# Tail of the expert stage: how the final norm, gain scaling and residual share the PSUM banks among PE, ScalarE and VectorE

A Trainium2 kernel in raw Bass, reviewed for correctness before it was run.

## The reference

~~~python
import jax, jax.numpy as jnp
from jax import lax
import numpy as np
D_MODEL = 1024
BATCH = 1
SEQ = 512
DEPTH = 1
DEC_BATCH = 8
DEC_SEQ = 1
PAST_LEN = 4096
PAGE_SIZE = 128
MIX = D_MODEL
RET_WIDTH = MIX // 2
RET_HEADS = 4
RET_DK = RET_WIDTH // RET_HEADS
RET_DV = RET_WIDTH // RET_HEADS
RET_CHUNK = 128
CONV_WIDTH = MIX - RET_WIDTH
CONV_K = 3
IN_COLS = 4 * RET_WIDTH + 3 * CONV_WIDTH
ROPE_BASE = 10000.0
PEER_HEADS = 8
PEER_NKEYS = 128
PEER_NEXPERTS = PEER_NKEYS * PEER_NKEYS
PEER_DKEY = 256
PEER_HALF = PEER_DKEY // 2
PEER_TOPK = 16
PEER_BLOCK = 128
N_MOD = 6
EPS = 1e-6
kernel_name = "hybrid_retention_shortconv_peer_step"
def rms_norm(x, g):
    xf = x.astype(jnp.float32)
    y = xf * lax.rsqrt(jnp.mean(xf * xf, axis=-1, keepdims=True) + EPS)
    return (y * g.astype(jnp.float32)).astype(x.dtype)
def modulate(x, shift, scale):
    return x * (1 + scale[:, None, :]) + shift[:, None, :]
def rotary(x, pos):
    half = x.shape[-1] // 2
    freqs = ROPE_BASE ** (-jnp.arange(half, dtype=jnp.float32) / half)
    ang = pos.astype(jnp.float32)[:, None] * freqs[None, :]
    cos = jnp.cos(ang)[None, :, None, :]
    sin = jnp.sin(ang)[None, :, None, :]
    x1, x2 = x[..., :half], x[..., half:]
    return jnp.concatenate([x1 * cos - x2 * sin, x1 * sin + x2 * cos], axis=-1)
def retention_log_decay():
    return jnp.log(1.0 - 2.0 ** (-5.0 - jnp.arange(RET_HEADS, dtype=jnp.float32)))
def retention_chunk(q, k, v, S0):
    L = q.shape[1]
    lg = retention_log_decay()
    idx = jnp.arange(L, dtype=jnp.float32)
    rel = idx[:, None] - idx[None, :]
    decay = jnp.where(rel[None] >= 0, jnp.exp(lg[:, None, None] * jnp.maximum(rel, 0.0)[None]), 0.0)
    scores = jnp.einsum('blhd,bmhd->bhlm', q, k) * decay[None]
    inner = jnp.einsum('bhlm,bmhe->blhe', scores, v)
    cross_decay = jnp.exp(lg[None, :] * (idx[:, None] + 1.0))
    cross = jnp.einsum('blhd,bhde->blhe', q, S0) * cross_decay[None, :, :, None]
    k_decay = jnp.exp(lg[None, :] * (L - 1.0 - idx[:, None]))
    S_new = jnp.exp(lg * L)[None, :, None, None] * S0 + jnp.einsum(
        'blhd,blhe->bhde', k * k_decay[None, :, :, None], v)
    return inner + cross, S_new
def retention_scan(q, k, v, S0):
    B, S, H, _ = q.shape
    C = RET_CHUNK if S % RET_CHUNK == 0 else S
    n = S // C
    def to_chunks(a):
        return a.reshape(B, n, C, H, a.shape[-1]).transpose(1, 0, 2, 3, 4)
    def step(Sc, blk):
        qc, kc, vc = blk
        o, Sn = retention_chunk(qc, kc, vc, Sc)
        return Sn, o
    S_fin, o = lax.scan(step, S0, (to_chunks(q), to_chunks(k), to_chunks(v)))
    o = o.transpose(1, 0, 2, 3, 4).reshape(B, S, H, v.shape[-1])
    return o, S_fin
def retention_group(q, k, v, g, S0, pos):
    B, S, _ = q.shape
    qf = rotary(q.astype(jnp.float32).reshape(B, S, RET_HEADS, RET_DK), pos)
    kf = rotary(k.astype(jnp.float32).reshape(B, S, RET_HEADS, RET_DK), pos) * (RET_DK ** -0.5)
    vf = v.astype(jnp.float32).reshape(B, S, RET_HEADS, RET_DV)
    o, S_new = retention_scan(qf, kf, vf, S0.astype(jnp.float32))
    mu = jnp.mean(o, axis=-1, keepdims=True)
    var = jnp.mean(jnp.square(o - mu), axis=-1, keepdims=True)
    o = ((o - mu) * lax.rsqrt(var + EPS)).reshape(B, S, RET_WIDTH)
    out = (jax.nn.silu(g.astype(jnp.float32)) * o).astype(q.dtype)
    return out, S_new
def short_conv_group(bg, cg, xv, conv_w, conv_b, buf):
    S = xv.shape[1]
    u = cg * xv
    ext = jnp.concatenate([buf.astype(u.dtype), u], axis=1)
    y = conv_b[None, None, :]
    for j in range(CONV_K):
        y = y + ext[:, j:j + S, :] * conv_w[j][None, None, :]
    return bg * y, ext[:, -(CONV_K - 1):, :]
def peer_ffn(h, w_q, sub_keys, u_tab, v_tab):
    B, S, D = h.shape
    t = h.reshape(B * S, D)
    T = t.shape[0]
    n_blocks = -(-T // PEER_BLOCK)
    pad = n_blocks * PEER_BLOCK - T
    t = jnp.pad(t, ((0, pad), (0, 0))).reshape(n_blocks, PEER_BLOCK, D)
    keys_f = sub_keys.astype(jnp.float32)
    def block(xb):
        P = xb.shape[0]
        q = jnp.einsum('pd,dk->pk', xb, w_q).astype(jnp.float32).reshape(P, PEER_HEADS, 2, PEER_HALF)
        s = jnp.einsum('phcd,hcnd->phcn', q, keys_f)
        s1, i1 = lax.top_k(s[:, :, 0], PEER_TOPK)
        s2, i2 = lax.top_k(s[:, :, 1], PEER_TOPK)
        cand = (s1[..., :, None] + s2[..., None, :]).reshape(P, PEER_HEADS, PEER_TOPK * PEER_TOPK)
        cidx = (i1[..., :, None] * PEER_NKEYS + i2[..., None, :]).reshape(P, PEER_HEADS, PEER_TOPK * PEER_TOPK)
        top_s, top_pos = lax.top_k(cand, PEER_TOPK)
        eidx = jnp.take_along_axis(cidx, top_pos, axis=-1).reshape(P, PEER_HEADS * PEER_TOPK)
        gate = jax.nn.softmax(top_s, axis=-1).reshape(P, PEER_HEADS * PEER_TOPK)
        u = u_tab[eidx]
        a = jax.nn.gelu(jnp.einsum('pd,ped->pe', xb, u))
        coef = gate.astype(xb.dtype) * a
        return jnp.einsum('pe,ped->pd', coef, v_tab[eidx])
    out = lax.map(block, t)
    return out.reshape(n_blocks * PEER_BLOCK, D)[:T].reshape(B, S, D)
def layer(x, c, pos, S0, buf, w_ada, b_ada, g_pre1, g_post1, g_pre2, g_post2,
          w_in, w_out, conv_w, conv_b, w_q, sub_keys, u_tab, v_tab):
    mod = jnp.einsum('bd,de->be', jax.nn.silu(c), w_ada) + b_ada[None, :]
    sh1, sc1, gt1, sh2, sc2, gt2 = jnp.split(mod, N_MOD, axis=-1)
    h = modulate(rms_norm(x, g_pre1), sh1, sc1)
    proj = jnp.einsum('bsd,dc->bsc', h, w_in)
    cuts = [RET_WIDTH, 2 * RET_WIDTH, 3 * RET_WIDTH, 4 * RET_WIDTH,
            4 * RET_WIDTH + CONV_WIDTH, 4 * RET_WIDTH + 2 * CONV_WIDTH]
    q, k, v, g, bg, cg, xv = jnp.split(proj, cuts, axis=-1)
    r_out, S_new = retention_group(q, k, v, g, S0, pos)
    c_out, buf_new = short_conv_group(bg, cg, xv, conv_w, conv_b, buf)
    m = jnp.einsum('bsc,cd->bsd', jnp.concatenate([r_out, c_out], axis=-1), w_out)
    x = x + gt1[:, None, :] * rms_norm(m, g_post1)
    h = modulate(rms_norm(x, g_pre2), sh2, sc2)
    f = peer_ffn(h, w_q, sub_keys, u_tab, v_tab)
    x = x + gt2[:, None, :] * rms_norm(f, g_post2)
    return x, S_new, buf_new
def setup_inputs(seed: int = 0) -> dict:
    key = jax.random.key(seed)
    ks = jax.random.split(key, 24)
    f32 = jnp.float32
    nrm = lambda k, shape, s: jax.random.normal(k, shape, f32) * s
    D = D_MODEL
    return {
        "x_prompt": nrm(ks[0], (BATCH, SEQ, D), 1.0),
        "x_sample": nrm(ks[1], (DEC_BATCH, DEC_SEQ, D), 1.0),
        "c_prompt": nrm(ks[2], (BATCH, D), 1.0),
        "c_sample": nrm(ks[3], (DEC_BATCH, D), 1.0),
        "state_ret": nrm(ks[4], (DEPTH, DEC_BATCH, RET_HEADS, RET_DK, RET_DV), 0.5),
        "cache_conv": nrm(ks[5], (DEPTH, DEC_BATCH, CONV_K - 1, CONV_WIDTH), 1.0),
        "w_ada": nrm(ks[6], (DEPTH, D, N_MOD * D), 0.5 * D ** -0.5),
        "b_ada": nrm(ks[7], (DEPTH, N_MOD * D), 0.01),
        "g_pre1": 1.0 + nrm(ks[8], (DEPTH, D), 0.05),
        "g_post1": 1.0 + nrm(ks[9], (DEPTH, D), 0.05),
        "g_pre2": 1.0 + nrm(ks[10], (DEPTH, D), 0.05),
        "g_post2": 1.0 + nrm(ks[11], (DEPTH, D), 0.05),
        "w_in": nrm(ks[12], (DEPTH, D, IN_COLS), D ** -0.5),
        "w_out": nrm(ks[13], (DEPTH, MIX, D), MIX ** -0.5),
        "conv_w": nrm(ks[14], (DEPTH, CONV_K, CONV_WIDTH), CONV_K ** -0.5),
        "conv_b": nrm(ks[15], (DEPTH, CONV_WIDTH), 0.01),
        "w_q": nrm(ks[16], (DEPTH, D, PEER_HEADS * PEER_DKEY), D ** -0.5),
        "sub_keys": nrm(ks[17], (DEPTH, PEER_HEADS, 2, PEER_NKEYS, PEER_HALF), PEER_HALF ** -0.5),
        "u_tab": nrm(ks[18], (DEPTH, PEER_NEXPERTS, D), D ** -0.5),
        "v_tab": nrm(ks[19], (DEPTH, PEER_NEXPERTS, D), PEER_HEADS ** -0.5),
    }
def reference(x_prompt, x_sample, c_prompt, c_sample, state_ret, cache_conv,
              w_ada, b_ada, g_pre1, g_post1, g_pre2, g_post2,
              w_in, w_out, conv_w, conv_b, w_q, sub_keys, u_tab, v_tab):
    pos_p = jnp.arange(SEQ, dtype=jnp.int32)
    pos_s = PAST_LEN + jnp.arange(DEC_SEQ, dtype=jnp.int32)
    xp, xs = x_prompt, x_sample
    rp_list, cp_list, rs_list, cs_list = [], [], [], []
    for l in range(DEPTH):
        params = (w_ada[l], b_ada[l], g_pre1[l], g_post1[l], g_pre2[l], g_post2[l],
                  w_in[l], w_out[l], conv_w[l], conv_b[l], w_q[l], sub_keys[l], u_tab[l], v_tab[l])
        S0_p = jnp.zeros((BATCH, RET_HEADS, RET_DK, RET_DV), jnp.float32)
        buf_p = jnp.zeros((BATCH, CONV_K - 1, CONV_WIDTH), xp.dtype)
        xp, Sp, bp = layer(xp, c_prompt, pos_p, S0_p, buf_p, *params)
        xs, Ss, bs = layer(xs, c_sample, pos_s, state_ret[l], cache_conv[l], *params)
        rp_list.append(Sp)
        cp_list.append(bp)
        rs_list.append(Ss)
        cs_list.append(bs)
    ret_state_prompt = jnp.stack(rp_list, axis=0)
    conv_cache_prompt = jnp.stack(cp_list, axis=0)
    ret_state_sample = jnp.stack(rs_list, axis=0)
    conv_cache_sample = jnp.stack(cs_list, axis=0)
    return (xp, xs, ret_state_prompt, conv_cache_prompt, ret_state_sample, conv_cache_sample)
_drawn_inputs = setup_inputs
def setup_inputs(seed=0):
    import zlib
    import numpy as np
    out = dict(_drawn_inputs(seed))
    spreads = {}
    factors = {'g_post2': 3.875, 'conv_b': 3.468}
    for name, (base, spread) in spreads.items():
        noise = np.random.default_rng([zlib.crc32(name.encode()), seed]).standard_normal(out[name].shape)
        drawn = base * np.exp(spread * noise) if base else spread * noise
        out[name] = __import__('jax').numpy.asarray(drawn.astype(out[name].dtype))
    for name, factor in factors.items():
        out[name] = (out[name] * factor).astype(out[name].dtype)
    return out
~~~

## The kernel before

This version failed with a data race:

~~~text
PsumBankConflict: PSUM bank conflict (core 0): Activation READ(ps) and the earlier DVE READ(ps) both use PSUM bank 0, partitions 0-31, and nothing orders them: the earlier instruction is DVE instruction #2112 and engine Activation is only synchronized with DVE instructions through #2109. Two engines may not access one 2048-byte PSUM bank within the same 32-partition quadrant at the same time, reads included and whether or not their bytes overlap (here partitions 0-127 on DVE and 0-127 on Activation): the bank is one single-ported RAM per partition and the hardware does not arbitrate. On trn2 the NEFF runs to completion and NRT reports TRAINIUM_NC_ERROR_TYPE_PSUM_COLLISION (NRT_EXEC_COMPLETED_WITH_ERR, code 1004), a colliding read can return corrupted data and a colliding Activation or DVE write is mostly dropped; measured for every pairing of a PE write, an Activation read or write and a DVE read or write in one block, clean across quadrants and across banks. Order the two with a semaphore wait, or put them on different banks. (neuron-cc's scheduler fences such pairs, in a pass concourse does not run; Tile serializes the accesses to each PSUM bank.)
Prior Instruction I-22515 : DVE TensorCopy wait:S[f_mm]>=1 out=[dt.float32@h_set:[[4160, 128], [1, 448]]] in=[dt.float32@ps_set:[[4096, 128], [1, 448]]]  update:S[f_ok]++1
[cut]
~~~

Parts that the change does not touch are left out, as marked.

~~~python
from contextlib import ExitStack
import numpy as np
import concourse.bass as bass
from concourse import mybir
F32 = mybir.dt.float32
F32R = mybir.dt.float32r
U32 = mybir.dt.uint32
ALU = mybir.AluOpType
ACT = mybir.ActivationFunctionType
AX = mybir.AxisListType
P = 128
D = 1024
KD = D // P
SEQ = 512
NS = 8
T = SEQ + NS
TH = T // 2
RH = 4
CHUNKS = SEQ // P
CK = 3
PAST = 4096
EPS = 1e-6
WC = 256
WB = WC // P
NSLOT = 3
PH = 8
NK = 128
TOPK = 16
HK = PH * TOPK
TT = 112
TILES = -(-T // TT)
ND = (TILES - 1) * TT
TG = T - ND
CH = TT // 4
NCH = ND // CH
GB = 4
NGRP = NK // GB
AHEAD = NK
SCATTERED = 2
CLEARS = 16
LOWEST = -3.0e38
ADA, WIN, WOUT, WQ = "ada", "in", "out", "q"
ADA_AT = [part * KD // WB for part in (0, 2, 5, 6)]
# ... lines 44 to 52 left out
def build(nc, xT, cT, w_ada, b_ada, gains, w_in, w_out, w_q, keysT, utab, vtab, s0, conv_s, conv_w,
# ... lines 54 to 56 left out
    with outer:
        def sb(stack, name, shape, dt=F32, side="left"):
            return stack.enter_context(nc.sbuf_tensor(name, shape, dt, side=side))
        def sem(name):
            return outer.enter_context(nc.semaphore(name))
# ... lines 62 to 70 left out
        ps = outer.enter_context(nc.psum_tensor("ps", [P, 8, 512], F32))
# ... lines 72 to 75 left out
        def residual(note, await_step, m, slot, x_ok):
            rs_of_samples = rs[:, SEQ:T].unsqueeze(1).to_broadcast([P, KD, NS])
            await_step(note(nc.vector.tensor_tensor(tsm[:], m[:, :, SEQ:T], rs_of_samples, ALU.mult)))
            await_step(note(nc.vector.tensor_tensor(tsm[:], tsm[:], co[:, slot, :, 1:1 + NS], ALU.mult)))
            nc.vector.tensor_tensor(x[:, :, SEQ:T], x[:, :, SEQ:T], tsm[:], ALU.add)
            scaled = []
# ... lines 82 to 103 left out
def mixer_stage(nc, sem, sb, pair, halves, residual, on_chip, hh, hl, qp, io, w_dram):
# ... lines 105 to 107 left out
    with stack:
# ... lines 109 to 194 left out
        RING = 3
        SUMS = 3
# ... lines 197 to 202 left out
        SPLIT_ROWS = ROWS_1 + 2 * RH
# ... lines 204 to 219 left out
        N_IN, V_AT = 14, 4
        IN_AT = ROWS_1
        HEADS_AT = IN_AT + N_IN
        OUT_AT = HEADS_AT + 2 * RH
        Q_AT = OUT_AT + D // WC
        MIXED = 1 + KD
        SECOND = MIXED + RH
        ADA_BANKS = (((0, 1), 2, 0), ((7,), 7, WC), ((0,), 2, 0))
        def ada_part(n):
            return 0 if n < ROWS_1 else 1 if n < ROWS_2 else 2
        with nc.Block() as block:
# ... lines 231 to 272 left out
            def _(pe):
# ... lines 274 to 324 left out
                def norm_sums(k, ready, count):
# ... lines 326 to 329 left out
                    if k == KD - 1:
                        last.then_inc(ss_mm, 1)
                def blocks(n_loads, each_k=None, turns=range(KD), behind=None):
                    for n in range(n_loads):
                        s = parts()
# ... lines 335 to 467 left out
            def _(act):
# ... lines 469 to 478 left out
                def high(i):
                    n = split[i]
                    act.wait_ge(w_slot[n % NSLOT], 16 * (n // NSLOT + 1))
                    if i >= 2:
                        act.wait_ge(*used[i - 2])
                    nc.scalar.activation(wh[:, i % 2], wr[:, n % NSLOT], ACT.Copy).then_inc(wh_ok, 1)
                def root(n):
                    act.wait_ge(ms_ok, n)
                    nc.scalar.activation(rs[:], rs[:], ACT.Sqrt).then_inc(rt_ok, 1)
                def high_h(n, shift):
                    base = (n - 1) * (1 + KD)
                    act.wait_ge(hk_ok, base + 1)
                    nc.scalar.activation(hh[:, :, SEQ:T], tsm[:], ACT.Copy).then_inc(hh_ok, 1)
                    for k in range(KD):
                        act.wait_ge(hk_ok, base + k + 2)
# ... lines 494 to 497 left out
                act.wait_ge(silu_c, 1)
                nc.scalar.activation(cp[:, :, 0:1 + NS], cs[:], ACT.Copy).then_inc(chi_ok, 1)
                high(0)
                act.wait_ge(in_x, 16)
# ... lines 502 to 510 left out
                for i in range(N_IN):
                    if i + 1 < N_IN:
                        high(IN_AT + i + 1)
                    if i == V_AT + 1:
                        act.wait_ge(v_mm, 2)
                        nc.scalar.activation(vt[:], ps[:, 0:CHUNKS, :], ACT.Copy).then_inc(v_ok, 1)
                        nc.scalar.activation(vs[:], ps[:, CHUNKS, :], ACT.Copy).then_inc(v_ok, 1)
                    if V_AT + 2 <= i < V_AT + 4:
                        if i == V_AT + 2:
# ... lines 520 to 530 left out
                act.wait_ge(conv_ok, RH)
                nc.scalar.activation(hh[:, RH:KD], mix[:, RH:KD], ACT.Copy).then_inc(hc_ok, 1)
                high(HEADS_AT + 1)
                act.wait_ge(in_misc, 16 * 5)
                for hd in range(RH):
# ... lines 536 to 538 left out
                    for c in range(CHUNKS):
                        nc.scalar.activation(kd[:, c, :], ps[:, 4, c * P:(c + 1) * P], ACT.Copy,
                                             scale=kde[:, hd, c:c + 1]).then_inc(kd_ok, 1)
                    copy_rows(1)
                    if hd < RH - 1:
                        high(HEADS_AT + 2 * hd + 2)
                    act.wait_ge(o_mm, hd + 1)
                    nc.scalar.activation(qk[:, 1, hd, 0:SEQ], ps[:, 5, :], ACT.Copy).then_inc(o_ok, 1)
                    act.wait_ge(st_mm, hd + 1)
                    nc.scalar.activation(so[:, hd, :], ps[:, 6, 0:P], ACT.Copy).then_inc(st_ok, 1)
                    copy_rows(1)
                    if hd < RH - 1:
# ... lines 551 to 553 left out
                nc.scalar.activation(qk[:, 1, :, SEQ:T], ps[:, 2, 0:RH * NS].rearrange("p (h b) -> p h b", h=RH),
                                     ACT.Copy).then_inc(o_ok, 1)
                def high_rows(hd):
                    act.wait_ge(ret_ok, hd + 1)
                    nc.scalar.activation(hh[:, hd], mix[:, hd], ACT.Copy).then_inc(hh_ok, 1)
                for hd in range(RH):
                    if hd:
# ... lines 561 to 565 left out
                    act.wait_ge(ve_ok, hd + 1)
                    nc.scalar.activation(t2, t2, ACT.Sqrt).then_inc(sd_ok, 1)
                    if hd < RH - 1:
                        copy_rows(1)
# ... lines 570 to 590 left out
                for b in range(2 * PH):
                    if b % WB == 0 and Q_AT + b // WB + 1 < len(split):
                        high(Q_AT + b // WB + 1)
                    act.wait_ge(proj_mm, Q2 + b + 1)
                    nc.scalar.activation(halves(qp[:, b, :]), pair((Q2 + b) % RING), ACT.Copy).then_inc(qp_ok, 1)
                act.wait_ge(qp_ok, 2 * PH)
            @block.gpsimd
            def _(pool):
# ... lines 599 to 605 left out
                for hd in range(RH):
                    nc.gpsimd.tensor_scalar(state[:, :, hd, :], state[:, :, hd, :], 1.0 - 2.0 ** (-5 - hd),
                                            None, ALU.mult).then_inc(s0_ok, 1)
                pool.wait_ge(u_ok, RH)
                pool.wait_ge(in_misc, 16 * 5)
# ... lines 611 to 624 left out
            def _(dve):
# ... lines 626 to 660 left out
                def modulated(n, slot, shift, first_high):
# ... lines 662 to 666 left out
                    for k in range(KD + 2):
                        if k < KD:
                            nc.vector.scalar_tensor_tensor(h[:, k, 0:SEQ], x[:, k, 0:SEQ], co[:, slot, k, 0:1],
                                                           rs[:, 0:SEQ], ALU.mult, ALU.mult).then_inc(hk_ok, 1)
                        if k == 1:
                            dve.wait_ge(hh_ok, first_high + 1)
# ... lines 673 to 696 left out
                for i in range(N_IN):
# ... lines 698 to 725 left out
                    if i >= V_AT + 8:
                        dve.wait_ge(u_ok, RH)
                        for j in range(CK):
                            for b in range(WB * (i - V_AT - 8), WB * (i - V_AT - 7)):
                                y = mix[:, RH + b, :]
                                for tap, out in ((ext[:, b, j:j + SEQ], y[:, 0:SEQ]), (exs[:, b, j, :], y[:, SEQ:T])):
                                    if j == 0:
                                        last = nc.vector.tensor_scalar(out, tap, cw[:, b, 0:1], cw[:, b, CK:CK + 1],
                                                                       ALU.mult, ALU.add)
                                    else:
                                        last = nc.vector.scalar_tensor_tensor(out, tap, cw[:, b, j:j + 1], out,
                                                                              ALU.mult, ALU.add)
# ... lines 738 to 795 left out
def peer_stage(nc, sem, sb, pair, halves, residual, on_chip, hh, hl, packed, qp, io):
    x, h, mod, cst, gain, co, tsm, rs, ps = on_chip
    ones, ident, iota = cst[:, 0, :], cst[:, 1, :], cst[:, 2, :]
    starts, widths = cst[0:TT, 3, 0:TOPK], cst[0:TT, 3, TOPK:TOPK + 8]
    ROW = [TOPK // (r + 1) for r in range(TOPK)]
    AT = [sum(ROW[:r]) for r in range(TOPK)]
    NC = sum(ROW)
    NW, NH, NA, NV, NL, NG, NE = 3, 3, 2, 3, 3, 8, 2
    LEAD = 2
    NP, FIRST_PAIR = 4, 2
    PARTS = GB
    FIRST_LOW = 3
    A_TILE = 16
    EVERY = 9
    LAST = 2 * NK
    GCH = 16
    G0 = 8
    OH = 4
    SPREAD = TILES - 1 - SCATTERED
    BATCHES = SPREAD * TT // OH
# ... lines 816 to 827 left out
    def summed(n):
        return 0 if n < G0 else min(HK, -(-(n - G0 + 1) * HK // (NK - G0 - 1)))
    stack, early = ExitStack(), ExitStack()
    with stack:
# ... lines 832 to 846 left out
        def raw(m):
            j, at = divmod(m - NK, 2)
            return us[:, m % NW] if j < FIRST_PAIR else pairs[:, j % NP, at]
        def landed(m):
            j = (m - NK) // 2
# ... lines 852 to 876 left out
        early.close()
        aa = sb(stack, "aa", [P, NV, GB, ND])
        gt = sb(stack, "gt", [P, NV, NCH, GB, CH])
        ch = sb(stack, "ch", [P, NL, ND], F32R)
        cl = sb(stack, "cl", [P, NL, ND], F32R)
        fg = sb(stack, "fg", [TG, D])
        ag = sb(stack, "ag", [TG, HK])
        gr = sb(stack, "gr", [TG, 1])
        dr = sb(stack, "dr", [TT, ND // TT])
        acc = h
        squares = qp[:, 0:KD, :]
        gathered_squares = on_q[0:TG, KD * T:KD * T + D]
        TP = SEQ - ND
        ON_POOL = (0, 2, 4)
        in_keys = sem("in_keys")
        w_in = [sem(f"w_in{n}") for n in range(NW)]
        v_in = [sem(f"v_in{n}") for n in range(NP)]
        uh_ok = sem("uh_ok")
        ul_ok = sem("ul_ok")
        w_mm = sem("w_mm")
        a_ok = sem("a_ok")
        a_kept = [sem(f"a_kept{n}") for n in range(NA)]
        s_mm = sem("s_mm")
        s_ok = sem("s_ok")
        steps = sem("peer_dve")
        settled = sem("settled")
        best_ok = sem("best_ok")
        ex_ok = sem("ex_ok")
        pick_ok = sem("pick_ok")
        scattered = [sem(f"scattered{i}") for i in range(SCATTERED)]
        pt_mm = sem("pt_mm")
        pt_ok = sem("pt_ok")
        eq_ok = sem("eq_ok")
        g_mm = sem("gate_mm")
        g_ok = sem("gate_ok")
        kept = [sem(f"kept{c}") for c in range(2)]
        aa_in = [sem(f"aa_in{n}") for n in range(NV)]
        g_in = [sem(f"g_in{n}") for n in range(NV)]
        c_ok = sem("c_ok")
        ch_ok = sem("ch_ok")
        cl_ok = sem("cl_ok")
        ag_in = [sem(f"ag_in{n}") for n in range(HK // GCH)]
        vg_in = [sem(f"vg_in{n}") for n in range(NG)]
        fg_ok = sem("fg_ok")
        gms_ok = sem("gms_ok")
        grt_ok = sem("grt_ok")
        fn_ok = sem("fn_ok")
        f_mm = sem("f_mm")
        f_ok = sem("f_ok")
        fsq_ok = sem("fsq_ok")
        sum_ok = sem("sum_ok")
        ft_mm = sem("ft_mm")
        fss_mm, fms_ok, frt_ok, fr_ok = (sem(n) for n in ("fss_mm", "fms_ok", "frt_ok", "fr_ok"))
        fb_mm = sem("fb_mm")
        frs_ok = sem("frs_ok")
        t_ok = sem("t_ok")
        y_ok = sem("y_ok")
        yp_ok = sem("yp_ok")
        y_out = sem("y_out")
        def stored(n):
            return a_kept[n % NA], 32 * (n // NA + 1)
        products = io["ahead"].rearrange("n p t -> (n p t)")
        rows_of_a = products.rearrange("(g p t) -> g p t", p=P, t=GB * T)
        with nc.Block() as block:
            @block.sync
            def _(sp):
                def load(m):
                    if m >= NW:
                        sp.wait_ge(ul_ok, m - NW + 1)
                    src = io["utab"][m].rearrange("p k e -> p (k e)") if m < NK else io["vtab"][:, m - NK, :]
                    sp.dma_start(us[:, m % NW], src).then_inc(w_in[m % NW], 16)
                def load_pair(j):
                    if j < FIRST_PAIR + NP:
                        sp.wait_ge(w_mm, NK)
                    else:
                        sp.wait_ge(ul_ok, NK + 2 * (j - NP + 1))
                    for part in range(PARTS):
                        n, at = divmod(part, PARTS // 2)
                        columns = slice(at * 2 * D // PARTS, (at + 1) * 2 * D // PARTS)
                        sp.dma_start(pairs[:, j % NP, n, columns], io["vtab"][:, 2 * j + n, columns])\
                            .then_inc(v_in[j % NP], 16)
                def keep(m):
                    to, at = rows_of_a[m // GB], m % GB
                    sp.wait_ge(a_ok, m + 1)
                    for low, high, base in ((0, ND, 0), (ND, T, GB * ND)):
                        width = high - low
                        sp.dma_start(to[:, base + at * width:base + (at + 1) * width], a[:, m % NA, low:high])\
                            .then_inc(a_kept[m % NA], 16)
                def store(c):
                    sp.wait_ge(g_ok, -(-(c + 1) * CH // OH))
                    sp.dma_start(io["gates"][:, :, SCATTERED * TT // CH + c].rearrange("g p a t -> p g (a t)"),
                                 stage[:, c % 2].rearrange("p (g a) t -> p g (a t)", a=GB)).then_inc(kept[c % 2], 16)
                def coefficients(q):
# ... lines 970 to 978 left out
                    for at in range(PARTS):
                        sp.dma_start(aa[:, q % NV, at], rows_of_a[q][:, at * ND:(at + 1) * ND])\
                            .then_inc(aa_in[q % NV], 16)
                    for at in range(PARTS):
# ... lines 983 to 1006 left out
                for k in range(KD):
                    if k in ON_POOL:
                        sp.wait_ge(yp_ok, ON_POOL.index(k) + 1)
                    else:
                        sp.wait_ge(y_ok, k + 1 - len([n for n in ON_POOL if n < k]))
                    sp.dma_start(io["yT"][:, k], x[:, k]).then_inc(y_out, 16)
                sp.wait_ge(y_out, 16 * KD)
            @block.tensor
            def _(pe):
# ... lines 1016 to 1025 left out
                def turn():
                    pe.wait_ge(pick_ok, TILES - 1)
                    pe.wait_ge(s_ok, 4 * TILES)
                    for i in range(SPREAD):
                        for j in range(3):
                            src = gate[:, SCATTERED + i, :] if j == 2 else spread[:, i, j, :]
                            last = nc.tensor.transpose(ps[:, i, j * TT:(j + 1) * TT], src, ident[0:TT, 0:TT])
                        last.then_inc(pt_mm, 1)
                def matrices(b):
                    pe.wait_ge(eq_ok, b + 1)
                    if b >= 2:
                        pe.wait_ge(g_ok, b - 1)
                    else:
                        pe.wait_ge(pt_ok, SPREAD)
                    for t in range(OH):
# ... lines 1041 to 1069 left out
                for n in range(NK):
# ... lines 1071 to 1073 left out
                    for k in range(KD):
                        hi, lo = (w[:, m % NH, k * P:(k + 1) * P] for w in (uh, ul))
                        for q, (w, r) in enumerate(((hi, cl), (hi, ch), (lo, ch))):
                            last = nc.tensor.matmul(ps[:, k, 0:ND], w, r[:, n % NL, :],
                                                    start=(n == 0 and q == 0), stop=(n == NK - 1 and q == 2))
                        if n == NK - 1:
                            last.then_inc(f_mm, 1)
                    if n < NK - 1:
                        last.then_inc(w_mm, 1)
                pe.wait_ge(fn_ok, 1)
                pe.wait_ge(f_ok, 2)
                pe.wait_ge(fsq_ok, 2)
                for k in range(KD):
                    columns = fg[:, k * P:(k + 1) * P]
                    nc.tensor.transpose(ps[:, 0, k * TP:(k + 1) * TP], columns[0:TP], ident[0:TP, 0:TP])
                    last = nc.tensor.transpose(ps[:, 1, ND + k * NS:ND + (k + 1) * NS], columns[TP:TG],
                                               ident[TP:TG, TP:TG])
                last.then_inc(ft_mm, 1)
                pe.wait_ge(sum_ok, 1)
                for c in range(ND // TT):
                    last = nc.tensor.matmul(ps[0:TT, 1, c:c + 1], squares[:, 0, c * TT:(c + 1) * TT], ones[:, 0:1],
                                            start=True, stop=True)
                last.then_inc(fss_mm, 1)
                pe.wait_ge(fr_ok, 1)
                for c in range(ND // TT):
                    last = nc.tensor.matmul(ps[:, 1, c * TT:(c + 1) * TT], dr[:, c:c + 1].to_broadcast([TT, P]),
                                            ident[0:TT, 0:TT], start=True, stop=True)
                last.then_inc(fb_mm, 1)
            @block.scalar
            def _(act):
                def high(m):
                    act.wait_ge(*landed(m))
                    if m >= NH:
                        act.wait_ge(w_mm, m - NH + 1)
                    nc.scalar.activation(uh[:, m % NH], raw(m), ACT.Copy).then_inc(uh_ok, 1)
                def gelu(m):
                    act.wait_ge(w_mm, m + 1)
# ... lines 1111 to 1113 left out
                def scores(i, first, past):
                    if i and first == 0:
                        act.wait_ge(pick_ok, i)
                    for m in range(first, past):
                        act.wait_ge(s_mm, i * 4 + m + 1)
                        rows = min(TT, T - i * TT)
                        nc.scalar.activation(s[0:rows, 4 * m:4 * m + 4, :], ps[0:rows, m % 2, :]
                                             .rearrange("p (j n) -> p j n", n=NK), ACT.Copy).then_inc(s_ok, 1)
                def exponential(i):
                    act.wait_ge(best_ok, i + 1)
                    nc.scalar.activation(ex[:], ex[:], ACT.Exp).then_inc(ex_ok, 1)
                def copied(b):
                    act.wait_ge(g_mm, b + 1)
                    at, gates = b * OH, ps[:, b % 2, :].rearrange("p (t n) -> p t n", t=OH)
                    while at < (b + 1) * OH:
# ... lines 1129 to 1132 left out
                        last = nc.scalar.activation(
                            stage[:, c % 2, :, at - c * CH:upto - c * CH].rearrange("p n t -> p t n"),
                            gates[:, at - b * OH:upto - b * OH, :], ACT.Copy)
                        at = upto
                    last.then_inc(g_ok, 1)
                def high_coefficients(n):
                    act.wait_ge(c_ok, n + 1)
                    if n >= NL:
                        act.wait_ge(w_mm, NK + n - NL + 1)
                    nc.scalar.activation(ch[:, n % NL], aa[:, n // GB % NV, n % GB], ACT.Copy).then_inc(ch_ok, 1)
                for m in range(LEAD):
                    high(m)
                scores(0, 0, 4)
                for m in range(LAST):
                    if m + LEAD < LAST:
                        high(m + LEAD)
                    for b in batches_of(m - 1):
                        copied(b)
                    if m < NK:
                        gelu(m)
                    if m == B0 - 1:
                        for i in range(SPREAD):
                            act.wait_ge(pt_mm, i + 1)
                            nc.scalar.activation(pt[:, i], ps[:, i, 0:3 * TT].rearrange("p (j t) -> p j t", j=3),
                                                 ACT.Copy).then_inc(pt_ok, 1)
                    for i in range(TILES):
                        if i and m == score_block(i):
                            scores(i, 0, 2)
                        if i and m == score_block(i) + 1:
                            scores(i, 2, 4)
                        if m == exp_block(i):
                            exponential(i)
                    if 0 <= m + LEAD - NK + 1 < NK:
                        high_coefficients(m + LEAD - NK + 1)
                act.wait_ge(gms_ok, 1)
                nc.scalar.activation(gr[:], gr[:], ACT.Sqrt).then_inc(grt_ok, 1)
                for k in range(KD):
                    act.wait_ge(f_mm, k + 1)
                    nc.scalar.activation(squares[:, k, 0:ND], ps[:, k, 0:ND], ACT.Square).then_inc(fsq_ok, 1)
                act.wait_ge(fms_ok, 1)
                nc.scalar.activation(dr[:], dr[:], ACT.Sqrt).then_inc(frt_ok, 1)
                act.wait_ge(fb_mm, 1)
                nc.scalar.activation(rs[:, 0:ND], ps[:, 1, 0:ND], ACT.Copy).then_inc(frs_ok, 1)
                act.wait_ge(frs_ok, 1)
            @block.gpsimd
            def _(pool):
                gates = io["gates"].rearrange("g p c a t -> (g p c a t)").unsqueeze(1)
                words = products.unsqueeze(1)
                values = io["vtab"].rearrange("a b d -> (a b) d")
                pool.wait_ge(io["cleared"], 16 * CLEARS)
                for i, hd in [(0, hd) for hd in range(4)] + [(1 - n % 2, n // 2 + 4 * (n % 2)) for n in range(PH)]\
                        + [(1, hd) for hd in range(4, PH)]:
                    pool.wait_ge(pick_ok, i + 1)
                    if hd:
                        pool.wait_ge(scattered[i], 16 * TOPK * hd)
                    for r in range(hd * TOPK, (hd + 1) * TOPK):
                        nc.gpsimd.indirect_dma_start(
                            out=gates, out_offset=bass.IndirectOffsetOnAxis(ap=where[:, i, r:r + 1], axis=0),
                            in_=gate[:, i, r:r + 1], in_offset=None, compute_op=ALU.add).then_inc(scattered[i], 16)
                pool.wait_ge(pick_ok, TILES)
                pool.wait_ge(g_ok, BATCHES)
                for m in range(NK - NA, NK):
                    pool.wait_ge(*stored(m))
                for r in range(-GCH, HK):
                    if r + GCH < HK:
                        at = r + GCH
                        nc.gpsimd.indirect_dma_start(
                            out=ag[:, at:at + 1], out_offset=None, in_=words,
                            in_offset=bass.IndirectOffsetOnAxis(ap=where[0:TG, TILES - 1, at:at + 1], axis=0))\
                            .then_inc(ag_in[at // GCH], 16)
                    if r >= 0:
                        if r >= NG:
                            pool.wait_ge(fg_ok, r - NG + 1)
                        nc.gpsimd.indirect_dma_start(
                            out=vg[:, r % NG, :], out_offset=None, in_=values,
                            in_offset=bass.IndirectOffsetOnAxis(ap=row[0:TG, r:r + 1], axis=0))\
                            .then_inc(vg_in[r % NG], 16)
                for n, k in enumerate(ON_POOL):
                    pool.wait_ge(t_ok, k + 1)
                    nc.gpsimd.tensor_tensor(x[:, k, 0:ND], x[:, k, 0:ND], acc[:, k, 0:ND], ALU.add).then_inc(yp_ok, 1)
                pool.wait_ge(yp_ok, len(ON_POOL))
            @block.vector
            def _(dve):
# ... lines 1216 to 1236 left out
                def one_hots(b):
# ... lines 1238 to 1241 left out
                    for t in range(OH):
                        i, at = divmod(b * OH + t, TT)
                        key1, key2, value = (pt[:, i, j, at:at + 1] for j in range(3))
                        nc.vector.tensor_scalar(ga[:, b % NE, t, :], iota, key1, value, ALU.is_equal, ALU.mult)
                        last = nc.vector.tensor_scalar(eq[:, b % NE, t, :], iota, key2, None, ALU.is_equal)
                    last.then_inc(eq_ok, 1)
                def between(n=1):
# ... lines 1249 to 1252 left out
                def choose(i):
# ... lines 1254 to 1377 left out
                    settle()
                    wide, tall, base = (T, TG, GB * ND) if i == TILES - 1 else (ND, CH, i * TT * GB)
                    step(nc.vector.tensor_scalar(flat[:], flat[:], float(GB * wide),
                                                float(base + GB * tall - P * GB * wide), ALU.mult, ALU.add))
# ... lines 1382 to 1384 left out
                    settle()
                    at = token[0:TT, 0:1] if i == TILES - 1 else token[0:TT, 1:2]
                    nc.vector.tensor_scalar(where[:, i, :], flat[:], at, None, ALU.add).then_inc(pick_ok, 1)
                def coefficients(n):
                    q, at = divmod(n, GB)
# ... lines 1390 to 1397 left out
                def gathered():
# ... lines 1399 to 1408 left out
                    nc.vector.scalar_tensor_tensor(fg[:], vg[:, r % NG, :], ag[:, r:r + 1], fg[:],
                                                   ALU.mult, ALU.add).then_inc(fg_ok, 1)
                step(nc.vector.tensor_tensor(rs[:, 0:P], ident, iota, ALU.mult))
                await_step(done[0])
                step(nc.vector.tensor_reduce(token[:, 0:1], rs[:, 0:P], AX.X, ALU.add))
                await_step(done[0])
                step(nc.vector.tensor_scalar(token[:, 1:2], token[:, 0:1], float(CH), None, ALU.is_ge))
                for c in range(2, TT // CH):
                    await_step(done[0])
                    step(nc.vector.scalar_tensor_tensor(token[:, 1:2], token[:, 0:1], float(c * CH), token[:, 1:2],
                                                        ALU.is_ge, ALU.add))
                await_step(done[0])
                step(nc.vector.scalar_tensor_tensor(token[:, 1:2], token[:, 1:2], float((GB - 1) * CH), token[:, 0:1],
                                                    ALU.mult, ALU.add))
                for _ in range(FIRST_LOW):
                    low()
                for i in range(TILES):
                    choose(i)
                    while lows[0] < FIRST_LOW + A_TILE * (i + 1):
                        low()
                for m in range(lows[0], LAST):
                    n = m - NK
                    if n == -LEAD:
                        dve.wait_ge(kept[0], 16 * (SPREAD * TT // CH // 2))
                        dve.wait_ge(kept[1], 16 * (SPREAD * TT // CH // 2))
                        nc.vector.memset(fg[:], 0.0)
                    if 0 <= n + LEAD < NK:
                        coefficients(n + LEAD)
                    low()
                    if 0 <= n + 1 < NK:
                        low_coefficients(n + 1)
                    while n >= 0 and sums[0] < summed(n):
                        gathered()
                dve.wait_ge(fg_ok, HK)
                step(nc.vector.tensor_tensor(gathered_squares, fg[:], fg[:], ALU.mult))
                await_step(done[0])
                step(nc.vector.tensor_reduce(gr[:], gathered_squares, AX.X, ALU.add))
                await_step(done[0])
                nc.vector.tensor_scalar(gr[:], gr[:], 1.0 / D, EPS, ALU.mult, ALU.add).then_inc(gms_ok, 1)
                dve.wait_ge(grt_ok, 1)
                step(nc.vector.reciprocal(gr[:], gr[:]))
                await_step(done[0])
                nc.vector.tensor_scalar(fg[:], fg[:], gr[:], None, ALU.mult).then_inc(fn_ok, 1)
                for k in range(2):
                    dve.wait_ge(f_mm, k + 1)
                    nc.vector.tensor_copy(acc[:, k, 0:ND], ps[:, k, 0:ND]).then_inc(f_ok, 1)
                for k in range(1, KD):
                    dve.wait_ge(fsq_ok, k + 1)
                    last = nc.vector.tensor_tensor(squares[:, 0, 0:ND], squares[:, 0, 0:ND], squares[:, k, 0:ND],
                                                   ALU.add)
                    if k < KD - 1:
                        await_step(step(last))
                last.then_inc(sum_ok, 1)
                dve.wait_ge(ft_mm, 1)
                step(nc.vector.tensor_tensor(
                    acc[:, :, ND:SEQ], ps[:, 0, :].rearrange("p (k t) -> p k t", k=KD),
                    co[:, 3, :, 0:1].to_broadcast([P, KD, TP]), ALU.mult))
                step(nc.vector.tensor_tensor(tsm[:], ps[:, 1, ND:SEQ].rearrange("p (k t) -> p k t", k=KD),
                                             co[:, 3, :, 1:1 + NS], ALU.mult))
                dve.wait_ge(fss_mm, 1)
                nc.vector.tensor_scalar(dr[:], ps[0:TT, 1, 0:ND // TT], 1.0 / D, EPS, ALU.mult, ALU.add)\
                    .then_inc(fms_ok, 1)
                await_step(done[0])
                nc.vector.tensor_tensor(x[:, :, ND:SEQ], x[:, :, ND:SEQ], acc[:, :, ND:SEQ], ALU.add)
                dve.wait_ge(frt_ok, 1)
                nc.vector.reciprocal(dr[:], dr[:]).then_inc(fr_ok, 1)
                nc.vector.tensor_tensor(x[:, :, SEQ:T], x[:, :, SEQ:T], tsm[:], ALU.add)
                dve.wait_ge(fb_mm, 1)
                def scaled(k):
                    m, scale = (acc[:, k, 0:ND], ps[:, 1, 0:ND]) if k < 2 else (ps[:, k, 0:ND], rs[:, 0:ND])
                    if k == 2:
                        dve.wait_ge(frs_ok, 1)
                    nc.vector.scalar_tensor_tensor(acc[:, k, 0:ND], m, co[:, 3, k, 0:1], scale,
                                                   ALU.mult, ALU.mult).then_inc(t_ok, 1)
                def added(k):
                    if k in ON_POOL:
                        return
                    dve.wait_ge(t_ok, k + 1)
                    nc.vector.tensor_tensor(x[:, k, 0:ND], x[:, k, 0:ND], acc[:, k, 0:ND], ALU.add).then_inc(y_ok, 1)
                for k in range(KD):
                    scaled(k)
                    if k:
                        added(k - 1)
                added(KD - 1)
def kernel(**inputs):
    from concourse import bacc
    from concourse.bass_utils import run_bass_kernel_spmd
    f32 = np.float32
    a = {k: np.asarray(v) for k, v in inputs.items()}
    laid = {}
    def rows_to_partitions(m):
        return np.ascontiguousarray(m.reshape(-1, P, m.shape[-1]).transpose(1, 0, 2))
    def columns(w):
        return np.ascontiguousarray(w.reshape(KD, P, -1, WC).transpose(2, 1, 0, 3))
    tokens = np.concatenate([a["x_prompt"][0], a["x_sample"][:, 0]])
    laid["xT"] = rows_to_partitions(tokens.T)
    laid["cT"] = rows_to_partitions(np.concatenate([a["c_prompt"], a["c_sample"]]).T)
    laid["w_ada"] = columns(a["w_ada"][0])
    laid["b_ada"] = np.ascontiguousarray(a["b_ada"][0].reshape(-1, P).T)
    laid["gains"] = np.ascontiguousarray(
        np.stack([a[n][0].reshape(KD, P) for n in ("g_pre1", "g_post1", "g_pre2", "g_post2")]).transpose(2, 0, 1))
    laid["w_in"] = columns(a["w_in"][0])
    laid["w_out"] = columns(a["w_out"][0])
    laid["w_q"] = columns(a["w_q"][0])
    laid["keysT"] = np.ascontiguousarray(a["sub_keys"][0].reshape(2 * PH, NK, P).transpose(2, 0, 1))
    laid["utab"] = np.ascontiguousarray(a["u_tab"][0].reshape(NK, NK, KD, P).transpose(1, 3, 2, 0))
    laid["vtab"] = np.ascontiguousarray(a["v_tab"][0].reshape(NK, NK, D))
    laid["s0"] = np.ascontiguousarray(a["state_ret"][0].transpose(2, 0, 1, 3))
    laid["conv_s"] = np.ascontiguousarray(a["cache_conv"][0].reshape(NS, CK - 1, RH, P).transpose(3, 2, 1, 0))
    laid["conv_w"] = np.ascontiguousarray(
# ... lines 1519 to 1521 left out
    where = np.concatenate([np.arange(SEQ), np.full(NS, PAST)]).astype(f32)
    angle = (freqs[:, None] * where[None, :]).astype(f32).astype(np.float64)
    cos = np.concatenate([np.cos(angle)] * 2)
    sin = np.concatenate([np.sin(angle), -np.sin(angle)])
    laid["trig"] = np.ascontiguousarray(
        np.stack([cos, sin, cos * P ** -0.5, sin * P ** -0.5]).transpose(1, 0, 2).astype(f32))
    gamma = 1.0 - 2.0 ** (-5.0 - np.arange(RH))
    rel = np.arange(SEQ)[None, :] - np.arange(P)[:, None]
    laid["decay"] = np.where(rel >= 0, gamma[:, None, None] ** np.maximum(rel, 0), 0.0).astype(f32)
    age = SEQ - 1 - np.arange(SEQ).reshape(CHUNKS, P)
    laid["kdecay"] = np.ascontiguousarray((gamma[:, None, None] ** age).transpose(2, 0, 1).astype(f32))
    width = [TOPK // (r + 1) for r in range(TOPK)]
    rows = np.zeros((P, P))
    rows[:, :TOPK] = np.cumsum([0] + width[:-1])
    rows[:, TOPK:TOPK + 8] = width[:8]
    laid["consts"] = np.ascontiguousarray(np.stack(
        [np.ones((P, P)), np.eye(P), np.tile(np.arange(P), (P, 1)), rows]).transpose(1, 0, 2).astype(f32))
    laid["starts"] = np.repeat(np.eye(P, dtype=f32)[:, P - NS:, None], P, 2)
    nc = bacc.Bacc("TRN2", target_bir_lowering=False, num_devices=1)
    args = {k: nc.dram_tensor(k, v.shape, F32, kind="ExternalInput").ap() for k, v in laid.items()}
    outs = {"yT": (P, KD, T), "ret_p": (P, RH, P), "conv_p": (P, RH, CK - 1), "ret_s": (P, NS, RH, P),
            "conv_so": (P, RH, CK - 1, NS)}
    args |= {k: nc.dram_tensor(k, v, F32, kind="ExternalOutput").ap() for k, v in outs.items()}
    args["gates_dram"] = nc.dram_tensor("gates_dram", (NGRP, P, NCH, GB, CH), F32, kind="Internal").ap()
    args["ahead_dram"] = nc.dram_tensor("ahead_dram", (AHEAD, P, T), F32, kind="Internal").ap()
    build(nc, **args)
    r = run_bass_kernel_spmd(nc, [laid], core_ids=[0]).results[0]
    y = r["yT"].transpose(2, 1, 0).reshape(T, D)
    return (y[None, :SEQ], y[SEQ:, None, :],
            r["ret_p"].transpose(1, 0, 2)[None, None],
            r["conv_p"].transpose(2, 1, 0).reshape(1, 1, CK - 1, RH * P),
            r["ret_s"].transpose(1, 2, 0, 3)[None],
            r["conv_so"].transpose(3, 2, 1, 0).reshape(1, NS, CK - 1, RH * P))
~~~

## The change

The change removes the PSUM bank sharing between ScalarE and VectorE in the last norm of the expert stage. VectorE now takes banks 0 and 1 out only after ScalarE has squared them, and multiplies by the post-norm gain on the way. ScalarE evacuates banks 2 to 7 with the same gain as its activation scale, so the copy of the broadcast norm factor into `rs` and its semaphore `frs_ok` go away. Each final product then reads an SBUF operand from `acc` and the broadcast factor from bank 1 alone.

~~~diff
--- before.py
+++ after.py
@@ -922,14 +922,14 @@
         grt_ok = sem("grt_ok")
         fn_ok = sem("fn_ok")
         f_mm = sem("f_mm")
         f_ok = sem("f_ok")
+        fm_ok = sem("fm_ok")
         fsq_ok = sem("fsq_ok")
         sum_ok = sem("sum_ok")
         ft_mm = sem("ft_mm")
         fss_mm, fms_ok, frt_ok, fr_ok = (sem(n) for n in ("fss_mm", "fms_ok", "frt_ok", "fr_ok"))
         fb_mm = sem("fb_mm")
-        frs_ok = sem("frs_ok")
         t_ok = sem("t_ok")
         y_ok = sem("y_ok")
         yp_ok = sem("yp_ok")
         y_out = sem("y_out")
@@ -1168,13 +1168,14 @@
                 nc.scalar.activation(gr[:], gr[:], ACT.Sqrt).then_inc(grt_ok, 1)
                 for k in range(KD):
                     act.wait_ge(f_mm, k + 1)
                     nc.scalar.activation(squares[:, k, 0:ND], ps[:, k, 0:ND], ACT.Square).then_inc(fsq_ok, 1)
-                act.wait_ge(fms_ok, 1)
-                nc.scalar.activation(dr[:], dr[:], ACT.Sqrt).then_inc(frt_ok, 1)
-                act.wait_ge(fb_mm, 1)
-                nc.scalar.activation(rs[:, 0:ND], ps[:, 1, 0:ND], ACT.Copy).then_inc(frs_ok, 1)
-                act.wait_ge(frs_ok, 1)
+                for k in range(2, KD):
+                    if k == KD - 2:
+                        act.wait_ge(fms_ok, 1)
+                        nc.scalar.activation(dr[:], dr[:], ACT.Sqrt).then_inc(frt_ok, 1)
+                    nc.scalar.activation(acc[:, k, 0:ND], ps[:, k, 0:ND], ACT.Copy, scale=co[:, 3, k, 0:1])                        .then_inc(fm_ok, 1)
+                act.wait_ge(fm_ok, KD - 2)
             @block.gpsimd
             def _(pool):
                 gates = io["gates"].rearrange("g p c a t -> (g p c a t)").unsqueeze(1)
                 words = products.unsqueeze(1)
@@ -1449,10 +1450,10 @@
                 step(nc.vector.reciprocal(gr[:], gr[:]))
                 await_step(done[0])
                 nc.vector.tensor_scalar(fg[:], fg[:], gr[:], None, ALU.mult).then_inc(fn_ok, 1)
                 for k in range(2):
-                    dve.wait_ge(f_mm, k + 1)
-                    nc.vector.tensor_copy(acc[:, k, 0:ND], ps[:, k, 0:ND]).then_inc(f_ok, 1)
+                    dve.wait_ge(fsq_ok, k + 1)
+                    nc.vector.tensor_scalar(acc[:, k, 0:ND], ps[:, k, 0:ND], co[:, 3, k, 0:1], None, ALU.mult)                        .then_inc(f_ok, 1)
                 for k in range(1, KD):
                     dve.wait_ge(fsq_ok, k + 1)
                     last = nc.vector.tensor_tensor(squares[:, 0, 0:ND], squares[:, 0, 0:ND], squares[:, k, 0:ND],
                                                    ALU.add)
@@ -1474,13 +1475,13 @@
                 nc.vector.reciprocal(dr[:], dr[:]).then_inc(fr_ok, 1)
                 nc.vector.tensor_tensor(x[:, :, SEQ:T], x[:, :, SEQ:T], tsm[:], ALU.add)
                 dve.wait_ge(fb_mm, 1)
                 def scaled(k):
-                    m, scale = (acc[:, k, 0:ND], ps[:, 1, 0:ND]) if k < 2 else (ps[:, k, 0:ND], rs[:, 0:ND])
-                    if k == 2:
-                        dve.wait_ge(frs_ok, 1)
-                    nc.vector.scalar_tensor_tensor(acc[:, k, 0:ND], m, co[:, 3, k, 0:1], scale,
-                                                   ALU.mult, ALU.mult).then_inc(t_ok, 1)
+                    if k < 2:
+                        dve.wait_ge(f_ok, k + 1)
+                    else:
+                        dve.wait_ge(fm_ok, k - 1)
+                    nc.vector.tensor_tensor(acc[:, k, 0:ND], acc[:, k, 0:ND], ps[:, 1, 0:ND], ALU.mult).then_inc(t_ok, 1)
                 def added(k):
                     if k in ON_POOL:
                         return
                     dve.wait_ge(t_ok, k + 1)
~~~

## The check

The check is the build for the chip, then a run in the instruction-level simulator with its race detector on. The run must end, and the outputs must be finite and agree with the reference within bounds. The ways it can end:

A. it passes
B. a data race: two accesses to the same memory (SBUF, PSUM or DRAM) that nothing orders, a PSUM bank conflict among them
C. a semaphore race: a wait that different increments can meet, or an increment or clear that is not ordered with a wait and can change what the wait sees
D. deadlock or hang: instructions wait on each other for ever, whether the build finds the cycle, the simulator stops, or the run times out
E. NaN or inf turns up in an output or on the way
F. wrong values: finite, but they differ from the reference by more than the check allows
G. a read of memory that was never written or still holds another tile's data, or an access out of bounds
H. the build refuses the kernel: no space, an operand or instruction that the hardware rules do not allow, or a check of the builder such as low-precision accumulation
I. the chip stops the program with an error

## The review, before the run

The numbers are T = 520, TT = 112, ND = 448, TG = 72, TP = 64 and KD = 8. The earlier failure was reported at an Activation read, against the earlier `DVE TensorCopy` in this tail, so it is mainly what runs from there on that is new ground for the detector.

**Banks 0 and 1, ScalarE square against VectorE evacuation.** VectorE now waits `fsq_ok >= k + 1` before reading `ps[:, k, 0:ND]`. ScalarE's squares complete in order and it never returns to these banks. The reported conflict is closed.

**Banks 2 to 7.** Only ScalarE reads them: first the squares, then `acc[:, k, 0:ND]` with `scale=co[:, 3, k, 0:1]`. PE's last writes there are ordered by `f_mm`. Safe.

**Transposes into banks 0 and 1.** PE waits `fn_ok`, `f_ok >= 2` and `fsq_ok >= 2`, so both readers have finished. Columns fit: 8 * 64 = 512 in bank 0, and 448 + 8 * 8 = 512 in bank 1.

**Bank 1 after the transposes.** This place deserves the least trust.
- PE: `last.then_inc(ft_mm, 1)`, then `pe.wait_ge(sum_ok, 1)`, then four matmuls into `ps[0:TT, 1, c:c+1]`, partitions 0-111, columns 0-3.
- VectorE: `last.then_inc(sum_ok, 1)`, then `dve.wait_ge(ft_mm, 1)`, then a read of `ps[:, 0, :]`, then the `tsm` read of `ps[:, 1, ND:SEQ]`, and only then `dve.wait_ge(fss_mm, 1)`.

`sum_ok` is raised before the `tsm` read, so PE's write does not wait for that read. At that read VectorE knows PE only through `ft_mm`, which precedes the sum matmuls. Neither order is enforced.

The columns are disjoint (0-3 against 448-511), so no byte overlaps. The Trainium skill's PSUM page says the collision unit is bank and 32-partition quadrant, whatever the addresses. All four quadrants are shared here. The earlier tool message states the same rule and judges by what each engine has synchronized with, so favourable timing would not hide the pair. The old version had this pair too, later in the tail than the reported stop.

**Bank 1, later uses.** The sum read waits `fss_mm`. The broadcast matmuls wait `fr_ok`, raised by VectorE after both of its bank 1 reads. The products wait `fb_mm`. The old simultaneous ScalarE copy out of bank 1 is gone. Safe.

**Counts.** `fm_ok` reaches 6. VectorE waits `k - 1`, which is 1 to 6 for k = 2 to 7, and ScalarE ends on `KD - 2` = 6. `f_ok` reaches 2 and is waited on at 1 and 2. `frs_ok` has no use left in the shown code.

**Deadlock.** ScalarE waits `fms_ok` before copying banks 6 and 7. `fms_ok` needs `fss_mm`, which needs `sum_ok`, which needs the eight squares issued earlier. There is no cycle.

**`acc`.** ScalarE writes columns 0-447 for k >= 2, and VectorE writes 448-511, so they are disjoint. ScalarE has already waited `gms_ok` and all of `f_mm`. The in-place products wait `f_ok` or `fm_ok`, and Pool adds after `t_ok`.

**Squares and `dr`.** The adds wait `fsq_ok` and settle each step. `dr` passes through `fms_ok`, `frt_ok` and `fr_ok` in turn. Safe.

**Operand rules.** Each VectorE instruction here has one PSUM tensor. A ScalarE Copy with a per-partition scale is already used for `kd`. All new writes are float32 to SBUF.

**Numerics.** The product is still m * gain * scale with the gain applied first. The change affects rounding at most.

Chances: A 9%, B 84%, C 1%, D 1%, E 1%, F 2%, G 1%, H 1%, I 0%.
Forecast: B

## The result

The version failed with a data race.

~~~text
PsumBankConflict: PSUM bank conflict (core 0): PE WRITE(ps) and the earlier DVE READ(ps) both use PSUM bank 1, partitions 0-31, and nothing orders them: the earlier instruction is DVE instruction #2122 and engine PE is only synchronized with DVE instructions through #2120. Two engines may not access one 2048-byte PSUM bank within the same 32-partition quadrant at the same time, reads included and whether or not their bytes overlap (here partitions 0-127 on DVE and 0-111 on PE): the bank is one single-ported RAM per partition and the hardware does not arbitrate. On trn2 the NEFF runs to completion and NRT reports TRAINIUM_NC_ERROR_TYPE_PSUM_COLLISION (NRT_EXEC_COMPLETED_WITH_ERR, code 1004), a colliding read can return corrupted data and a colliding Activation or DVE write is mostly dropped; measured for every pairing of a PE write, an Activation read or write and a DVE read or write in one block, clean across quadrants and across banks. Order the two with a semaphore wait, or put them on different banks. (neuron-cc's scheduler fences such pairs, in a pass concourse does not run; Tile serializes the accesses to each PSUM bank.)
Prior Instruction I-22544 : DVE TensorTensor out=[dt.float32@tsm_set:[[64, 128], [1, 64]]] in=[dt.float32@ps_set+960:[[4096, 128], [1, 64]], dt.float32@co_set+217:[[288, 128], [9, 8], [1, 8]]] op=AluOpType.mult  update:S[peer_dve]++1
Current Instruction I-15998 :  PE Matmult wait:S[sum_ok]>=1 out=[dt.float32@ps_set+512:[[4096, 112], [1, 1]]] in=[dt.float32@cst_set:[[512, 128], [1, 1]], dt.float32@qp_set:[[8320, 128], [1, 112]]] start_tensor_calc=True stop_tensor_calc=True tile_size=(128, 128) tile_position=(0, 0) 
~~~

## The repair

A later version passed the same check. Against the failing version:

~~~diff
--- before.py
+++ after.py
@@ -917,18 +917,19 @@
         cl_ok = sem("cl_ok")
         ag_in = [sem(f"ag_in{n}") for n in range(HK // GCH)]
         vg_in = [sem(f"vg_in{n}") for n in range(NG)]
         fg_ok = sem("fg_ok")
         gms_ok = sem("gms_ok")
         grt_ok = sem("grt_ok")
         fn_ok = sem("fn_ok")
         f_mm = sem("f_mm")
         f_ok = sem("f_ok")
+        fs_ok = sem("fs_ok")
         fm_ok = sem("fm_ok")
         fsq_ok = sem("fsq_ok")
         sum_ok = sem("sum_ok")
         ft_mm = sem("ft_mm")
         fss_mm, fms_ok, frt_ok, fr_ok = (sem(n) for n in ("fss_mm", "fms_ok", "frt_ok", "fr_ok"))
         fb_mm = sem("fb_mm")
         t_ok = sem("t_ok")
         y_ok = sem("y_ok")
         yp_ok = sem("yp_ok")
@@ -1084,18 +1085,19 @@
                 pe.wait_ge(f_ok, 2)
                 pe.wait_ge(fsq_ok, 2)
                 for k in range(KD):
                     columns = fg[:, k * P:(k + 1) * P]
                     nc.tensor.transpose(ps[:, 0, k * TP:(k + 1) * TP], columns[0:TP], ident[0:TP, 0:TP])
                     last = nc.tensor.transpose(ps[:, 1, ND + k * NS:ND + (k + 1) * NS], columns[TP:TG],
                                                ident[TP:TG, TP:TG])
                 last.then_inc(ft_mm, 1)
                 pe.wait_ge(sum_ok, 1)
+                pe.wait_ge(fs_ok, 1)
                 for c in range(ND // TT):
                     last = nc.tensor.matmul(ps[0:TT, 1, c:c + 1], squares[:, 0, c * TT:(c + 1) * TT], ones[:, 0:1],
                                             start=True, stop=True)
                 last.then_inc(fss_mm, 1)
                 pe.wait_ge(fr_ok, 1)
                 for c in range(ND // TT):
                     last = nc.tensor.matmul(ps[:, 1, c * TT:(c + 1) * TT], dr[:, c:c + 1].to_broadcast([TT, P]),
                                             ident[0:TT, 0:TT], start=True, stop=True)
                 last.then_inc(fb_mm, 1)
@@ -1455,30 +1457,31 @@
                     nc.vector.tensor_scalar(acc[:, k, 0:ND], ps[:, k, 0:ND], co[:, 3, k, 0:1], None, ALU.mult)                        .then_inc(f_ok, 1)
                 for k in range(1, KD):
                     dve.wait_ge(fsq_ok, k + 1)
                     last = nc.vector.tensor_tensor(squares[:, 0, 0:ND], squares[:, 0, 0:ND], squares[:, k, 0:ND],
                                                    ALU.add)
                     if k < KD - 1:
                         await_step(step(last))
                 last.then_inc(sum_ok, 1)
                 dve.wait_ge(ft_mm, 1)
+                nc.vector.tensor_tensor(tsm[:], ps[:, 1, ND:SEQ].rearrange("p (k t) -> p k t", k=KD),
+                                        co[:, 3, :, 1:1 + NS], ALU.mult).then_inc(fs_ok, 1)
                 step(nc.vector.tensor_tensor(
                     acc[:, :, ND:SEQ], ps[:, 0, :].rearrange("p (k t) -> p k t", k=KD),
                     co[:, 3, :, 0:1].to_broadcast([P, KD, TP]), ALU.mult))
-                step(nc.vector.tensor_tensor(tsm[:], ps[:, 1, ND:SEQ].rearrange("p (k t) -> p k t", k=KD),
-                                             co[:, 3, :, 1:1 + NS], ALU.mult))
                 dve.wait_ge(fss_mm, 1)
                 nc.vector.tensor_scalar(dr[:], ps[0:TT, 1, 0:ND // TT], 1.0 / D, EPS, ALU.mult, ALU.add)\
                     .then_inc(fms_ok, 1)
                 await_step(done[0])
                 nc.vector.tensor_tensor(x[:, :, ND:SEQ], x[:, :, ND:SEQ], acc[:, :, ND:SEQ], ALU.add)
                 dve.wait_ge(frt_ok, 1)
                 nc.vector.reciprocal(dr[:], dr[:]).then_inc(fr_ok, 1)
+                dve.wait_ge(fs_ok, 1)
                 nc.vector.tensor_tensor(x[:, :, SEQ:T], x[:, :, SEQ:T], tsm[:], ALU.add)
                 dve.wait_ge(fb_mm, 1)
                 def scaled(k):
                     if k < 2:
                         dve.wait_ge(f_ok, k + 1)
                     else:
                         dve.wait_ge(fm_ok, k - 1)
                     nc.vector.tensor_tensor(acc[:, k, 0:ND], acc[:, k, 0:ND], ps[:, 1, 0:ND], ALU.mult).then_inc(t_ok, 1)
                 def added(k):
~~~

## Which parts matter

Each of these was run through the same check:

- only the part of the repair at lines 926 to 926 (from `fm_ok = sem("fm_ok")`) of the failing version: failed with a data race, as before
- only the part of the repair at lines 1467 to 1468 (from `step(nc.vector.tensor_tensor(tsm[:], ps[:, 1, ND:SEQ].rearrange("p (k `) of the failing version: gave wrong values ("output 0 (1, 512, 1024): relative error 2.483e-06 (under 2e-2 is asked for); farthest at (0, 370, 1022): 1.5977675914764404 for 1.5977228879928589 / output 1 (8, 1, 1024): relative error 1.003e+00 (under 2e-2 is asked for); farthest at (2, 0, 31): -1.0645880699157715 for 12.447379112243652 / output 2 (1, 1, 4, 128, 128): relative error 4.025e-06 (under 2e-2 is asked for); farthest at (0, 0, 3, 2, 106): 2.0166258811950684 for 2.0167195796966553")
- the repair without its part at lines 1093 to 1093 (from `for c in range(ND // TT):`) of the failing version: failed with a data race, as before
- the repair without its part at lines 1464 to 1464 (from `step(nc.vector.tensor_tensor(`) of the failing version: deadlocked ("DeadlockException: Deadlock detected! / simulate(): machine quiescent with 47 timeline(s) still parked — deadlock: /   core 0 I-15999: parked on DeviceAcquire { device: Engine { engine: PE, component: WAIT_STAGE }, role: OTHER, parts: DeviceParts { mask: 65535, mode: 0 } }")
- the repair without its part at lines 1467 to 1468 (from `step(nc.vector.tensor_tensor(tsm[:], ps[:, 1, ND:SEQ].rearrange("p (k `) of the failing version: failed with a data race ("RaceCondition: Single-core race (core 0) / WRITE(tsm) without proper synchronization with prior op WRITE(tsm) which is DVE instruction #2121, but this WRITE is only synchronized with DVE instructions through #2119. / Prior Instruction I-22544 : DVE TensorTensor wait:S[ft_mm]>=1 out=[dt.float32@tsm_set:[[64, 128], [1, 64]]] in=[dt.float32@ps_set+960:[[4096, 128], [1, 64]], dt.float32@co_set+217:[[288, 128], [9, 8], [1, 8]]] op=AluOpType.mult  update:S[fs_ok]++1")
- the repair without its part at lines 1476 to 1476 (from `nc.vector.tensor_tensor(x[:, :, SEQ:T], x[:, :, SEQ:T], tsm[:], ALU.ad`) of the failing version: passed the check

## Why

The fault is a missing order between one VectorE read and one PE write in PSUM bank 1. The change does not touch either line.

On VectorE the code order after the squares are summed is:
- the last add, with `last.then_inc(sum_ok, 1)`
- `dve.wait_ge(ft_mm, 1)`
- the product into `acc[:, :, ND:SEQ]`, which reads bank 0
- the product into `tsm`, which reads `ps[:, 1, ND:SEQ]`
- `dve.wait_ge(fss_mm, 1)`

On PE the transposes raise `ft_mm`. Then come `pe.wait_ge(sum_ok, 1)` and four matmuls into `ps[0:TT, 1, c:c + 1]`.

The message's numbers follow. PE is synchronized through #2120, the add that raises `sum_ok`. The `acc` product is #2121 and the `tsm` product is #2122, which nothing tells PE about. The addresses agree: `ps_set+960` is 512 + 448, bank 1 column 448, and `ps_set+512` is bank 1 column 0, so the matmul is the one with c = 0. The bytes are disjoint, but the bank and the quadrants are shared.

The change did remove the earlier conflict, between #2112 and ScalarE in bank 0. The run now gets past that place and stops at the next unordered pair. The same lines stand in the version before; whether they would have been reported there with only the first pair cured was not run.

The repair has two essential halves. The `tsm` product now carries `.then_inc(fs_ok, 1)`, and PE gains `pe.wait_ge(fs_ok, 1)` ahead of the sum matmuls. The increment sits on the reading instruction itself, so PE cannot start the sum matmuls into bank 1 until that read has completed. This cures the fault; it does not merely silence the checker.

The runs of parts support this:
- Declaring the semaphore alone leaves the race as before.
- The repair without the PE wait still races, so moving the read ahead of the `acc` product is not enough.
- Deleting only the old `tsm` product removes the race. Output 1, the sample tokens, is then wrong with relative error 1.003e+00, because this product is no longer written into `tsm`, while output 0 agrees to 2.483e-06. This read was therefore the only access the detector still objected to.
- Without the inserted product, nothing raises `fs_ok`. PE waits for it before the sum matmuls, and VectorE, which comes to `dve.wait_ge(fss_mm, 1)` first, waits for those matmuls. The tool reports a deadlock.
- Keeping the old product as well as the new one writes `tsm` twice on VectorE. The second write is synchronized only through #2119, hence a race on `tsm`. That is an artefact of the partial edit.
- Without the added `dve.wait_ge(fs_ok, 1)` the kernel passes. PE's matmuls wait for `fs_ok` and VectorE waits for `fss_mm`, so the order of `tsm` already follows through PE.

The move of the product is not shown to be necessary. A smaller form, not run, leaves it in place, replaces its `step(...)` with `.then_inc(fs_ok, 1)`, and adds the PE wait. The evidence does not settle whether that form passes.

## On a chip

It could do harm: the Trainium skill's PSUM page says that a TensorE write and a VectorE read in one bank and quadrant at the same time raise `PSUM_COLLISION` (status 1004), disjoint columns included, and that colliding reads mostly return wrong data. Nothing shown tells whether the two would overlap in time on a chip, since the bank 0 product stands between `sum_ok` and the `tsm` read, and PE may issue its four matmuls meanwhile.

## The review in hindsight

The review was right in letter and in place. The deciding step was to put both engines' instructions around `sum_ok` in code order: "`sum_ok` is raised before the `tsm` read, so PE's write does not wait for that read", together with the check of the opposite direction through `ft_mm` and `fss_mm`. It then did not let the disjoint columns, 0-3 against 448-511, close the suspicion, because the unit is bank and quadrant.

It also saw that the pair was already present before the change, later in the tail than the reported stop. The remaining places it called safe fit the runs: with this one pair ordered, the kernel passes. No real flaw stands out.

## What to carry to other kernels

When a detector stops at its first conflict, curing it may only move the run on to another; go over every later access to the same banks, unchanged lines included. For each PSUM bank, list accesses by bank and 32-partition quadrant and not by columns, and ask which semaphore tells the next engine that the last access, read or write, is complete. A semaphore raised by an instruction that precedes the read does not tell that the read is complete. Put the increment on the reading instruction and make the writer wait for it: in the runs above, the increment without the wait still raced, and the wait without the product that carries the increment deadlocked.
